# A change to a kernel

A Trainium2 kernel in Tile. Each change is traced through the code before it is run; then its result is given, and at the end why.

## The reference

~~~python
import numpy as np
def setup_inputs():
    batch, seq, hidden, n_heads = (16, 512, 768, 12)
    head_dim = hidden // n_heads
    return {'x': np.random.randn(batch, seq, hidden).astype(np.float32), 'weight': np.random.randn(hidden, hidden).astype(np.float32), 'cos': np.random.randn(seq, head_dim).astype(np.float32), 'sin': np.random.randn(seq, head_dim).astype(np.float32), 'n_heads': n_heads}
def reference(x: np.ndarray, weight: np.ndarray, cos: np.ndarray, sin: np.ndarray, n_heads: int) -> np.ndarray:
    batch, seq, hidden = x.shape
    head_dim = hidden // n_heads
    y = np.matmul(x, weight)
    y = y.reshape(batch, seq, n_heads, head_dim)
    y1, y2 = (y[..., :head_dim // 2].copy(), y[..., head_dim // 2:].copy())
    cos_exp = cos[np.newaxis, :, np.newaxis, :].copy()
    sin_exp = sin[np.newaxis, :, np.newaxis, :].copy()
    cos1, cos2 = (cos_exp[..., :head_dim // 2].copy(), cos_exp[..., head_dim // 2:].copy())
    sin1, sin2 = (sin_exp[..., :head_dim // 2].copy(), sin_exp[..., head_dim // 2:].copy())
    out1 = y1 * cos1 - y2 * sin1
    out2 = y2 * cos2 + y1 * sin2
    out = np.concatenate([out1, out2], axis=-1)
    return out.reshape(batch, seq, hidden).astype(np.float32)
import numpy as _np_drawn
_drawn = setup_inputs
def setup_inputs():
    _np_drawn.random.seed(54217700)
    return _drawn()
~~~

## The kernel

This version passes the check below.

~~~python
from contextlib import ExitStack
import numpy as np
import concourse.bass as bass
import concourse.tile as tile
from concourse import mybir
from concourse.bass import ds, ts
from concourse._compat import with_exitstack
FP32 = mybir.dt.float32
FP16 = mybir.dt.float16
MULT = mybir.AluOpType.mult
ADD = mybir.AluOpType.add
class Flow:
    def __init__(self, nc, tc):
        self.nc, self.tc = nc, tc
        self.eng = {
            "pe": nc.tensor, "dve": nc.vector, "act": nc.scalar,
            "pool": nc.gpsimd, "sp": nc.sync,
        }
        self.sems, self.count, self.known = {}, {}, {}
        self.wrote, self.readby = {}, {}
        self.seen = {e: {} for e in self.eng}
    def sem(self, name):
        if name not in self.sems:
            self.sems[name] = self.tc.alloc_semaphore("f_" + name)
            self.count[name] = 0
        return self.sems[name]
    def do(self, e, make, reads=(), writes=(), dma=None, tick=True, after=0):
        need = {}
        for k in reads:
            for s, v in self.wrote.get(k, {}).items():
                need[s] = max(need.get(s, 0), v)
        for k in writes:
            for d in (self.wrote, self.readby):
                for s, v in d.get(k, {}).items():
                    need[s] = max(need.get(s, 0), v)
        if e == "pe":
            need.pop("pe", None)
            if after:
                need["pe"] = after
        waits = self.settle(e, need)
        for s, v in waits[:-1]:
            self.eng[e].wait_ge(self.sem(s), v)
        i = make(self.eng[e])
        if waits:
            s, v = waits[-1]
            i.wait_op(self.sem(s), v, "sem-ge")
        name, step = (dma, 16) if dma else (e, 1)
        self.sem(name)
        at = self.count[name] + step
        if tick or dma:
            i.then_inc(self.sems[name], step)
            self.count[name] = at
            self.known[name, at] = dict(self.seen[e])
        for k in reads:
            d = self.readby.setdefault(k, {})
            d[name] = max(d.get(name, 0), at)
        for k in writes:
            self.wrote[k] = {name: at}
            self.readby[k] = {}
        return i
    def settle(self, e, need):
        seen = self.seen[e]
        left = [(s, v) for s, v in need.items() if seen.get(s, 0) < v]
        out = []
        for s, v in left:
            if any(
                (t, u) != (s, v) and self.known.get((t, u), {}).get(s, 0) >= v
                for t, u in left
            ):
                continue
            out.append((s, v))
        for s, v in left:
            seen[s] = max(seen.get(s, 0), v)
            for t, u in self.known.get((s, v), {}).items():
                seen[t] = max(seen.get(t, 0), u)
        return out
    def finish(self, e, keys):
        need = {}
        for k in keys:
            for d in (self.wrote, self.readby):
                for s, v in d.get(k, {}).items():
                    need[s] = max(need.get(s, 0), v)
        for s, v in self.settle(e, need):
            self.eng[e].wait_ge(self.sem(s), v)
@with_exitstack
def kernel_body(
    ctx: ExitStack,
    tc: tile.TileContext,
    x: bass.AP,
    weight: bass.AP,
    cos: bass.AP,
    sin: bass.AP,
    n_heads: int,
    out: bass.AP,
):
    ctx.enter_context(tc.tile_critical(no_gpsimd_drain=True))
    nc = tc.nc
    f = Flow(nc, tc)
    do = f.do
    P = nc.NUM_PARTITIONS
    B, S, H = x.shape
    NH = int(n_heads)
    D = H // NH
    HD = D // 2
    R = 32
    NQ = P // R
    NT = H // (2 * P)
    SB = S // P
    QB = 4
    NG = B * SB // QB
    NTILE = QB * NG
    CHUNKS = [(t, e) for t in range(NT) for e in range(2)]
    LAST = NG - 1
    BLOCKS = {}
    for g in range(2, 15):
        BLOCKS[g, 1] = "act" if BLOCKS else "sp"
    def sbuf(name, shape, dt):
        return nc.alloc_sbuf_tensor(name, shape, dt).ap()
    NX, NB, NC, NCP, NXT, NXP, NOV = 10, 4, 5, 2, 8, 4, 4
    ident = sbuf("ident", [P, P], FP16)
    cold = sbuf("cold", [P, 512], FP16)
    sin_sb = sbuf("sin_sb", [P, SB, D], FP32)
    csn = sbuf("csn", [P, 2, SB, D], FP32)
    w_raw = sbuf("w_raw", [P, NT, 2, H], FP32)
    w_sb = sbuf("w_sb", [P, NT, 2, H], FP16)
    w_un = sbuf("w_un", [P, NT, 2, H], FP16)
    xs_b = [sbuf(f"xs{i}", [P, H], FP32) for i in range(NX)]
    xb_b = [sbuf(f"xb{i}", [P, 2 * H], FP32) for i in range(NB)]
    xc_b = [sbuf(f"xc{i}", [P, H], FP16) for i in range(NC)]
    xd_b = [sbuf(f"xd{i}", [P, 2 * H], FP16) for i in range(NCP)]
    xt_b = [sbuf(f"xt{i}", [P, NT, 2, P], FP16) for i in range(NXT)]
    xp_b = [sbuf(f"xp{i}", [P, 2 * H], FP16) for i in range(NXP)]
    tq_mem = sbuf("tq", [P, 6144], FP32)
    w_flat = w_raw.rearrange("p t e n -> p (t e n)")
    W_HOME = [f"wr{t}{h}{u}" for t, h in CHUNKS for u in (0, 1)]
    def products(at, n, lo, hi):
        mem, base, name = (tq_mem, at, "tq") if at < 6144 else (w_flat, at - 6144, "tw")
        keys = {f"{name}{c // 256}" for j in range(2)
                for c in range(base + j * n + lo, base + j * n + hi, 256)}
        v = mem[:, base : base + 2 * n].rearrange("p (j n) -> p j n", j=2)
        return v[:, :, lo:hi], sorted(keys)
    HOMES0, HOMES, HOMESL = (0, 1024, 3072, 4096), (6144, 0, 3072), (0, 1024, 2048, 3072, 4096, 5120)
    ov_b = [sbuf(f"ov{i}", [P, QB * H], FP32) for i in range(NOV)]
    py = nc.alloc_psum_tensor("py", [P, 6 * 512], FP32).ap()
    pt2 = nc.alloc_psum_tensor("pt", [P, 2, 512], FP32).ap()
    pt_b = [pt2[:, i] for i in range(2)]
    HP = P // 2
    def ring(name, n, state={}):
        k = state.get((id(f), name), 0)
        state[id(f), name] = k + 1
        return k % n
    def copy(e, o, i_):
        return lambda eng: (
            eng.copy(out=o, in_=i_) if e == "act" else eng.tensor_copy(out=o, in_=i_)
        )
    def where(i):
        g, s = divmod(i, QB)
        return QB * (g // SB) + s, g % SB
    def pair_of(i):
        return i // QB, (i % QB) // 2
    def is_block(i):
        return pair_of(i) in BLOCKS
    xs, xc, xT = {}, {}, {}
    def load(i, e="sp"):
        b, r = where(i)
        k = ring("xs", NX)
        xs[i] = k
        do(e, lambda eng: eng.dma_start(
            out=xs_b[k], in_=x[b].rearrange("(p r) h -> r p h", r=SB)[r]),
            writes=[f"xs{k}"], dma=f"xs{k}")
    def load_quarter(gh, q):
        g, h = gh
        b, r = where(g * QB + 2 * h + q // 2)
        src = x[b].rearrange("(j a r) (q k) -> r q a j k", r=SB, a=R, q=2)[r, q % 2]
        k = xs[gh] = sorted(BLOCKS).index(gh) % NB
        e = BLOCKS[gh] if q > 1 else "sp"
        dst = xb_b[k].rearrange("p (j k) -> p j k", j=4)
        do(e, lambda eng: eng.dma_start(out=dst[ts(q, R)], in_=src),
           writes=[f"xb{k}q{q}"], dma=f"xb{k}{e}")
    wv = weight.rearrange("(m u t e) n -> t e u m n", u=2, t=NT, e=2)
    def load_w(c, e="sp"):
        t, h = c
        for u in range(2):
            do(e, lambda eng: eng.dma_start(out=w_raw[ts(u, HP), t, h], in_=wv[t, h, u]),
               writes=[f"wr{t}{h}{u}"], dma=f"w{t}{h}")
    def cast_w(c, e):
        t, h = c
        do(e, copy(e, w_sb[:, t, h], w_raw[:, t, h]),
           reads=[f"wr{t}{h}0", f"wr{t}{h}1"], writes=[f"w{t}{h}"])
    def cast(i, e):
        k = xs[i]
        c = ring("xc", NC)
        xc[i] = c
        do(e, copy(e, xc_b[c].rearrange("p (t u m e) -> p t u m e", t=NT, u=2, e=2),
                   xs_b[k].rearrange("p (m u t e) -> p t u m e", t=NT, u=2, e=2)),
           reads=[f"xs{k}"], writes=[f"xc{c}"])
    def turn(i, e):
        c = xc[i]
        k = ring("pt", 2)
        z = ring("xt", NXT)
        src = xc_b[c].rearrange("p (t m e) -> p t e m", t=NT, e=2)
        pt = pt_b[k].bitcast(FP16)[:, 0:H].rearrange("p (t e m) -> p t e m", t=NT, e=2)
        for t, h in CHUNKS:
            do("pe", lambda eng: eng.transpose(pt[:, t, h, :], src[:, t, h, :], ident),
               reads=[f"xc{c}", "ident"], writes=[f"pt{k}"], tick=(t, h) == CHUNKS[-1])
        do(e, copy(e, xt_b[z], pt), reads=[f"pt{k}"], writes=[f"xt{z}"])
        xT[i] = (lambda t, h: xt_b[z][:, t, h, :], f"xt{z}")
    def turn_rows(i, e):
        c = xc[i]
        z = ring("xt", NXT)
        src = xc_b[c].rearrange("p (t m e) -> p t e m", t=NT, e=2)
        pts = [pt_b[r].bitcast(FP16)[:, 0 : H // 2].rearrange(
            "p (t e m) -> p t e m", t=NT, e=2) for r in range(2)]
        for t, h in CHUNKS:
            for r in range(2):
                rows = ts(r, HP)
                do("pe", lambda eng: eng.transpose(
                    pts[r][:, t, h, :], src[rows, t, h, :], ident[rows, rows]),
                    reads=[f"xc{c}", "ident"], writes=[f"pt{r}"], tick=(t, h) == CHUNKS[-1])
        do(e, copy(e, xt_b[z].rearrange("p t e (r m) -> p r (t e) m", r=2),
                   pt2.bitcast(FP16)[:, :, 0 : H // 2].rearrange("p r (c m) -> p r c m", m=HP)),
           reads=["pt0", "pt1"], writes=[f"xt{z}"])
        xT[i] = (lambda t, h: xt_b[z][:, t, h, :], f"xt{z}")
    def cast_pair(gh, e="act"):
        k = xs[gh]
        c = ring("xd", NCP)
        xc[gh] = c
        do(e, copy(e, xd_b[c].rearrange("p (t j e) -> p t j e", t=2 * NT, e=2),
                   xb_b[k].rearrange("p (j t e) -> p t j e", t=2 * NT, e=2)),
           reads=[f"xb{k}q{q}" for q in range(NQ)], writes=[f"xd{c}"])
    def turn_pair(gh):
        g, h = gh
        z = ring("xp", NXP)
        dst = xp_b[z].bitcast(FP32)
        c = xc[gh]
        src, rd = xd_b[c].bitcast(FP32), [f"xd{c}"]
        v = xp_b[z].rearrange("p (t m e) -> p t e m", t=2 * NT, e=2)
        do("dve", lambda eng: eng.transpose(out=dst, in_=src), reads=rd, writes=[f"xp{z}"])
        xT[gh] = v, f"xp{z}"
    def mirror(u, t):
        do("dve", lambda eng: eng.tensor_copy(
            out=w_un[ts(1 - u, HP), t], in_=w_sb[ts(u, HP), t]),
            reads=[f"w{t}{h}" for h in (0, 1)], writes=[f"v{u}{t}"])
    def units(g):
        if g < LAST:
            cut = [2560] if g == LAST - 1 else []
            at = [0, 512, 1536, 2048] + cut + [3072]
            return [(c, z, py[:, c:z], [f"ps{b}" for b in range(c // 512, z // 512)], "pool")
                    for c, z in zip(at, at[1:])]
        u = [(c, c + 512, py[:, c : c + 512], [f"ps{c // 512}"], "pool")
             for c in range(0, 2048, 512)]
        if g == LAST:
            for k, (home, bank) in enumerate([
                (py[:, 2048:2304], "ps4"), (py[:, 2560:2816], "ps5"),
                (pt_b[0][:, 0:256], "pt0"), (pt_b[1][:, 0:256], "pt1"),
            ]):
                c = 2048 + 256 * k
                u.append((c, c + 256, home, [bank], "pool" if k < 1 else "dve"))
        return u
    def pieces(g, s):
        out_, lo = [], s * H
        for c0, c1, ps, banks, _ in units(g):
            step = 512 if len(banks) > 1 else c1 - c0
            for k, b in enumerate(banks):
                a, z = max(lo, c0 + k * step), min(lo + H, c0 + (k + 1) * step)
                if a < z:
                    out_.append((a, z, ps[:, a - c0 : z - c0], b))
        return out_
    def mm_piece(i, piece, c, start, stop, tick):
        g, s = divmod(i, QB)
        a, z, ps, bank = piece
        get, key = xT[i]
        t, h = c
        do("pe", lambda eng: eng.matmul(
            ps, get(t, h), w_sb[:, t, h, a - s * H : z - s * H], start=start, stop=stop),
            reads=[key, f"w{t}{h}"], writes=[bank], tick=tick)
    LAG = 1024
    closed = {}
    def walk(pair, r):
        g, h = gh = divmod(pair, 2)
        i, lo, rows = pair * 2, h * 1536, ts(r, HP)
        if gh in BLOCKS:
            plan = ([("only", [(0, 512)]), ("close", [(512, 768)])] if r == 0 else
                    [("open", [(768, 1024)]), ("only", [(1024, 1536)])])
        else:
            wide = [[(0, 512)], [(512, 768), (768, 1024)], [(1024, 1536)]]
            plan = [("close" if (k == 2) == (r == 0) else "open", wide[k])
                    for k in ((0, 1, 2) if r == 0 else (2, 0, 1))]
        for mode, parts in plan:
            for a, z in parts:
                s, cols, bank = a // H, z - a, (lo + a) // 512
                n0 = a - s * H
                if gh in BLOCKS:
                    v, key = xT[gh]
                    todo = []
                    for t in range(2 * NT):
                        own = (t < NT) == (r == 0)
                        u, tt = t // NT, t % NT
                        for c in range(2):
                            w = (w_sb if own else w_un)[rows, tt, c, n0 : n0 + cols]
                            wk = f"w{tt}{c}" if own else f"v{1 - r}{tt}"
                            todo.append((v[rows, t, c, :], w, [key, wk]))
                else:
                    get, key = xT[i + s]
                    todo = [(get(t, c)[rows], w_sb[rows, t, c, n0 : n0 + cols], [key, f"w{t}{c}"])
                            for t, c in CHUNKS]
                for n, (x_, w_, keys) in enumerate(todo):
                    begin, end = n == 0, n == len(todo) - 1
                    yield cols, (g, bank, py[:, lo + a : lo + z], x_, w_, keys,
                                 mode != "close" and begin and (a, z) == parts[0],
                                 mode == "close" and begin,
                                 end, end and (a, z) == parts[-1], mode)
    def one(g, bank, ps, x_, w_, keys, start, handed, ends, last, mode):
        after = closed[g, bank] if handed else 0
        do("pe", lambda eng: eng.matmul(
            ps, x_, w_, start=start, stop=mode != "open" and last, skip_group_check=True),
            reads=keys, writes=[f"ps{bank}"], tick=ends, after=after)
        if last and mode == "open":
            closed[g, bank] = f.count["pe"]
        elif last:
            ready.setdefault(g, set()).add(bank)
    ready, roped = {}, set()
    lines = [[], []]
    at = [0, LAG]
    def both(upto):
        while True:
            n = [(at[r], r) for r in (0, 1) if lines[r]]
            if not n or min(n)[0] >= upto:
                return
            r = min(n)[1]
            cols, what = lines[r].pop(0)
            at[r] += cols
            one(*what)
            g = what[0]
            for u in units(g):
                k = g, u[0]
                if k not in roped and {b for b in range(u[0] // 512, u[1] // 512)} <= ready.get(g, set()):
                    roped.add(k)
                    rope(g, u)
    ov_of = {}
    late, tq_of = [], [0]
    def rope(g, u):
        c0, c1, ps, banks, adder = u
        w, r = c1 - c0, g % SB
        nh = w // D
        whole = 0 < g < LAST - 1 and (g, c0 // 1536) != (LAST - 2, 1)
        if adder == "dve":
            k = len(late)
            tq, keys = xs_b[k][:, 0 : 2 * w].rearrange("p (j n) -> p j n", j=2), [f"xs{k}"]
        elif 0 < g < LAST:
            lo = c0 % 1536
            if lo == 0:
                tq_of[0] = HOMES[ring("tq", len(HOMES))]
            tq, keys = products(tq_of[0], 1536, lo, lo + w)
            if tq_of[0] >= 6144:
                keys = keys + W_HOME
        else:
            homes = HOMESL if g else HOMES0
            tq, keys = products(homes[ring(f"tq{g}", len(homes))], w, 0, w)
        do("dve", lambda eng: eng.tensor_tensor(
            out=tq.rearrange("p j (h d) -> p j h d", d=D),
            in0=ps.rearrange("p (h d) -> p h d", d=D)
            .unsqueeze(1).broadcast_to((P, 2, nh, D)),
            in1=csn[:, :, r, :].unsqueeze(2).broadcast_to((P, 2, nh, D)),
            op=MULT), reads=banks + ["csn"], writes=keys)
        if g not in ov_of:
            ov_of[g] = ring("ov", NOV)
        o = ov_of[g]
        if whole:
            if c0 % 1536 == 0:
                return
            c0, w = c0 - 512, 1536
            tq, keys = products(tq_of[0], 1536, 0, 1536)
        def add():
            do(adder, lambda eng: eng.tensor_tensor(
                out=ov_b[o][:, ds(c0, w)].rearrange("p (h t d) -> p h t d", t=2, d=HD),
                in0=tq[:, 0].rearrange("p (h t d) -> p h t d", t=2, d=HD),
                in1=tq[:, 1].rearrange("p (h t d) -> p h t d", t=2, d=HD)[:, :, ::-1, :],
                op=ADD), reads=[q for q in keys if q not in W_HOME], writes=[f"ov{o}c{c}" for c in range(c0, c1, 64)])
        if adder == "dve":
            late.append(add)
        else:
            add()
    def store(g, c0, c1, e):
        o = ov_of[g]
        b, r = where(g * QB)
        s0, s1 = c0 // H, -(-c1 // H)
        dst = out.rearrange("b (p r) h -> r p b h", r=SB)[r, :, b + s0 : b + s1]
        src = ov_b[o].rearrange("p (b h) -> p b h", b=QB)[:, s0:s1]
        if (c1 - c0) % H:
            dst = dst[:, 0, c0 - s0 * H : c1 - s0 * H]
            src = src[:, 0, c0 - s0 * H : c1 - s0 * H]
        do(e, lambda eng: eng.dma_start(out=dst, in_=src),
           reads=[f"ov{o}c{c}" for c in range(c0, c1, 64)], dma=f"ov{o}_{c0}")
    do("dve", lambda eng: eng.memset(cold, 0.0), writes=["cold"])
    do("pool", lambda eng: eng.memset(ident, 0.0), writes=["ident"])
    do("pool", lambda eng: eng.affine_select(
        out=ident, in_=ident, compare_op=mybir.AluOpType.not_equal, fill=1.0,
        base=0, pattern=[[-1, P]], channel_multiplier=1), writes=["ident"])
    order = [0, 1, "w0", 2, "w1", "w2", 3, "w3", "w4", "w5"]
    for k in order:
        if isinstance(k, int):
            load(k)
        else:
            load_w(CHUNKS[int(k[1])])
    do("sp", lambda eng: eng.dma_start(
        out=csn[:, 0], in_=cos.rearrange("(p r) d -> p r d", r=SB)), writes=["cos"], dma="cos")
    do("sp", lambda eng: eng.dma_start(
        out=sin_sb, in_=sin.rearrange("(p r) d -> p r d", r=SB)), writes=["sin"], dma="sin")
    fetch, quarters = [], []
    soon = sorted(BLOCKS)
    for i in range(QB, NTILE):
        if soon and i >= soon[0][0] * QB + 2 * soon[0][1] - 4:
            quarters += [(soon[0], q) for q in range(NQ) if q < 2 or BLOCKS[soon[0]] == "sp"]
            soon.pop(0)
        if not is_block(i):
            fetch.append(i)
            if quarters:
                fetch.append(quarters.pop(0))
        elif quarters and quarters[0][0] == pair_of(i):
            fetch.append(quarters.pop(0))
    fetched = [0]
    xs_used, xb_used = [0], [0]
    xs_sent, xb_sent = [4], [0]
    def pump():
        while fetched[0] < len(fetch):
            j = fetch[fetched[0]]
            if isinstance(j, int):
                if xs_sent[0] - xs_used[0] >= NX:
                    return
                load(j)
                xs_sent[0] += 1
            else:
                if j[1] == 0:
                    if xb_sent[0] - xb_used[0] >= NB:
                        return
                    xb_sent[0] += 1
                load_quarter(*j)
            fetched[0] += 1
    WARM = 12
    warmed = [0]
    def warm(k):
        for _ in range(k):
            b = warmed[0] % 6
            do("pe", lambda eng: eng.matmul(
                py[:, ts(b, 512)], cold[:, 0:P], cold, start=True, stop=warmed[0] < WARM - 6),
                reads=["cold"], writes=[f"ps{b}"], tick=False)
            warmed[0] += 1
    def mm0(i, c):
        last = c == CHUNKS[-1]
        ps = pieces(0, i)
        for p in ps:
            a, z, _, bank = p
            stop = last and (z % 512 == 0)
            mm_piece(i, p, c, False, stop, tick=last or p is ps[-1])
    def castx(i, e):
        cast(i, e)
        xs_used[0] += 1
    U0 = units(0)
    warm(9)
    castx(0, "act")
    turn(0, "dve")
    castx(1, "act")
    warm(3)
    turn(1, "dve")
    castx(2, "act")
    cast_w(CHUNKS[0], "dve")
    for i in (0, 1):
        mm0(i, CHUNKS[0])
    turn(2, "act")
    castx(3, "act")
    for c in CHUNKS[1:3]:
        cast_w(c, "dve")
        for i in (0, 1):
            mm0(i, c)
    for c in CHUNKS[:2]:
        mm0(2, c)
    turn(3, "act")
    mm0(2, CHUNKS[2])
    for c in CHUNKS[3:5]:
        cast_w(c, "dve")
        for i in (0, 1, 2):
            mm0(i, c)
    cast_w(CHUNKS[5], "dve")
    do("dve", lambda eng: eng.tensor_copy(
        out=csn[:, 1, :, 0:HD], in_=sin_sb[:, :, HD:D]), reads=["sin"], writes=["csn1"])
    do("dve", lambda eng: eng.tensor_scalar_mul(
        out=csn[:, 1, :, HD:D], in0=sin_sb[:, :, 0:HD], scalar1=-1.0),
        reads=["sin", "csn1", "cos"], writes=["csn"])
    assert not quarters
    pump()
    rows_on = [False]
    state = {"cast": 4, "turn": 4, "bturn": 0}
    pairs = sorted(BLOCKS)
    def casts(upto, most=NTILE):
        while state["cast"] < min(upto, NTILE) and most > 0:
            most -= 1
            i = state["cast"]
            state["cast"] += 1
            if not is_block(i):
                castx(i, "act")
            elif i % 2 == 0:
                cast_pair(pair_of(i))
                xb_used[0] += 1
            pump()
    def turns(upto, most=NTILE):
        while state["turn"] < min(upto, NTILE) and most > 0:
            i = state["turn"]
            state["turn"] += 1
            if not is_block(i):
                most -= 1
                (turn_rows if rows_on[0] else turn)(i, "act")
    def bturns(upto):
        while state["bturn"] < len(pairs):
            gh = pairs[state["bturn"]]
            if gh[0] * QB + 2 * gh[1] >= upto:
                return
            turn_pair(gh)
            state["bturn"] += 1
    stores = {}
    for g in range(LAST):
        for h in (0, 2):
            i = QB * (g + 1) + h
            q = (g, h * H, (h + 2) * H, "act")
            if g < 3:
                i += g + 1
            elif g < LAST - 4:
                i += QB
            elif g < LAST - 2:
                i = QB * (LAST - 2) + 2 * (g - LAST + 4) + h // 2
            else:
                q = q[:3] + ("sp",)
            stores.setdefault(i, []).append(q)
    pieces_at = {}
    for n, (g, h) in enumerate(pairs):
        if BLOCKS[g, h] == "act":
            for q, lead in ((2, 10), (3, 9)):
                pieces_at.setdefault(g * QB + 2 * h - lead, []).append(((g, h), q))
    C_AHEAD, T_AHEAD, B_AHEAD = 5, 3, 4
    for i in (0, 1):
        mm0(i, CHUNKS[5])
    rope(0, U0[0])
    rope(0, U0[1])
    mm0(2, CHUNKS[5])
    rope(0, U0[2])
    casts(6)
    for c in CHUNKS[:3]:
        mm0(3, c)
    turns(5)
    for c in CHUNKS[3:5]:
        mm0(3, c)
    turns(6)
    mm0(3, CHUNKS[5])
    rope(0, U0[3])
    casts(8)
    for i in range(QB, NTILE):
        g, s = divmod(i, QB)
        us = units(g)
        done_to = (s + 1) * H
        rows_on[0] = QB <= i < QB * LAST - 1
        if g < LAST:
            if s % 2 == 0:
                for r in range(2):
                    lines[r].extend(walk(i // 2, r))
            for n in range(1, 4):
                both((i - QB) * 4608 + n * 1536)
                if n == 1 and i > QB:
                    turns(i + T_AHEAD, 1)
        if i == QB * LAST:
            both(NTILE * 4608)
        for p in pieces(g, s) if g == LAST else ():
            a, z, _, bank = p
            for c in CHUNKS:
                mm_piece(i, p, c, c == CHUNKS[0], c == CHUNKS[-1],
                         tick=c == CHUNKS[-1])
            for u in us:
                if u[1] == z:
                    rope(g, u)
        bturns(i + B_AHEAD)
        turns(i + 1 + (T_AHEAD if i > QB else 2), 1)
        if i - QB - 1 in range(6):
            mirror((i - QB - 1) % 2, (i - QB - 1) // 2)
        casts(i + 1 + (C_AHEAD if i > QB else 4), 1 + i % 2)
        for piece in pieces_at.get(i, ()):
            load_quarter(*piece)
        for q in stores.get(i, ()):
            store(*q)
        if g == LAST:
            if s == 2:
                store(g, 0, H, "sp")
            if s == 3:
                store(g, H, 2 * H, "act")
    nc.gpsimd.drain()
    store(LAST, 2 * H, 2048, "sp")
    store(LAST, 2048, 3 * H, "act")
    for k, add in enumerate(late):
        c = 3 * H + 256 * k
        add()
        store(LAST, c, c + 256, "act" if k == 1 else "sp")
    f.finish("sp", [f"ov{o}c{c}" for o in range(NOV) for c in range(0, QB * H, 64)])
_INS = ['x', 'weight', 'cos', 'sin', 'n_heads']
_OUTS = [((16, 512, 768), 'float32')]
_NUMBERS = {'n_heads': 12}
def kernel(**inputs):
    import numpy as _np
    import concourse.bacc as _bacc
    import concourse.tile as _tile
    from concourse import mybir as _mybir
    from concourse.bass_utils import run_bass_kernel_spmd as _run
    nc = _bacc.Bacc("TRN2", target_bir_lowering=False, num_devices=1)
    arrays, args = {}, []
    for name in _INS:
        if name in _NUMBERS:
            args.append(_NUMBERS[name])
            continue
        a = _np.ascontiguousarray(inputs[name])
        if a.dtype.kind in "iu":
            a = a.astype(_np.int64)
        arrays[f"in_{name}_dram"] = a
        args.append(nc.dram_tensor(f"in_{name}_dram", a.shape, _mybir.dt.from_np(a.dtype), kind="ExternalInput").ap())
    for i, (shape, dtype) in enumerate(_OUTS):
        dt = _mybir.dt.from_np(_np.dtype(dtype))
        args.append(nc.dram_tensor(f"out_{i}_dram", shape, dt, kind="ExternalOutput").ap())
    with _tile.TileContext(nc) as tc:
        kernel_body(tc, *args)
    r = _run(nc, [arrays], core_ids=[0])
    got = tuple(r.results[0][f"out_{i}_dram"] for i in range(len(_OUTS)))
    return got[0]
~~~

## The check

Each version is built for the chip and then run in the instruction-level simulator with its race detector on. The run must end, and the outputs must be finite and agree with the reference within bounds. A version can fail by a data race, a semaphore race, a deadlock, NaN or inf, wrong values, a read of memory that it has not written, or a refusal by the build. The simulator fills memory that was never written with NaN and refuses most reads of bytes that still belong to an earlier tile. Tile gives a tile its slot at its first write; tiles of one tag take their slots in the order in which the code first writes them, while other ready work may be reordered; a deadlock over slots is found when the kernel is built.

## Change 1, to the kernel above

~~~diff
--- before.py
+++ after.py
@@ -112,7 +112,7 @@
     CHUNKS = [(t, e) for t in range(NT) for e in range(2)]
     LAST = NG - 1
     BLOCKS = {}
-    for g in range(2, 15):
+    for g in range(3, 15):
         BLOCKS[g, 1] = "act" if BLOCKS else "sp"
     def sbuf(name, shape, dt):
         return nc.alloc_sbuf_tensor(name, shape, dt).ap()
@@ -237,10 +237,12 @@
         v = xp_b[z].rearrange("p (t m e) -> p t e m", t=2 * NT, e=2)
         do("dve", lambda eng: eng.transpose(out=dst, in_=src), reads=rd, writes=[f"xp{z}"])
         xT[gh] = v, f"xp{z}"
-    def mirror(u, t):
-        do("dve", lambda eng: eng.tensor_copy(
-            out=w_un[ts(1 - u, HP), t], in_=w_sb[ts(u, HP), t]),
-            reads=[f"w{t}{h}" for h in (0, 1)], writes=[f"v{u}{t}"])
+    def mirror():
+        for u in range(2):
+            do("sp", lambda eng: eng.dma_start(
+                out=w_un[ts(1 - u, HP)].rearrange("p t e n -> p (t e n)"),
+                in_=w_sb[ts(u, HP)].rearrange("p t e n -> p (t e n)")),
+                reads=[f"w{t}{h}" for t, h in CHUNKS], writes=[f"v{u}"], dma=f"v{u}")
     def units(g):
         if g < LAST:
             cut = [2560] if g == LAST - 1 else []
@@ -298,7 +300,7 @@
                         u, tt = t // NT, t % NT
                         for c in range(2):
                             w = (w_sb if own else w_un)[rows, tt, c, n0 : n0 + cols]
-                            wk = f"w{tt}{c}" if own else f"v{1 - r}{tt}"
+                            wk = f"w{tt}{c}" if own else f"v{1 - r}"
                             todo.append((v[rows, t, c, :], w, [key, wk]))
                 else:
                     get, key = xT[i + s]
@@ -408,11 +410,13 @@
     do("sp", lambda eng: eng.dma_start(
         out=sin_sb, in_=sin.rearrange("(p r) d -> p r d", r=SB)), writes=["sin"], dma="sin")
     fetch, quarters = [], []
-    soon = sorted(BLOCKS)
+    soon, soon_mirror = sorted(BLOCKS), sorted(BLOCKS)[0][0] * QB + 2
     for i in range(QB, NTILE):
         if soon and i >= soon[0][0] * QB + 2 * soon[0][1] - 4:
             quarters += [(soon[0], q) for q in range(NQ) if q < 2 or BLOCKS[soon[0]] == "sp"]
             soon.pop(0)
+        if i == soon_mirror:
+            fetch.append("mirror")
         if not is_block(i):
             fetch.append(i)
             if quarters:
@@ -425,7 +429,9 @@
     def pump():
         while fetched[0] < len(fetch):
             j = fetch[fetched[0]]
-            if isinstance(j, int):
+            if j == "mirror":
+                mirror()
+            elif isinstance(j, int):
                 if xs_sent[0] - xs_used[0] >= NX:
                     return
                 load(j)
@@ -578,8 +584,6 @@
                     rope(g, u)
         bturns(i + B_AHEAD)
         turns(i + 1 + (T_AHEAD if i > QB else 2), 1)
-        if i - QB - 1 in range(6):
-            mirror((i - QB - 1) % 2, (i - QB - 1) // 2)
         casts(i + 1 + (C_AHEAD if i > QB else 4), 1 + i % 2)
         for piece in pieces_at.get(i, ()):
             load_quarter(*piece)
~~~

### Trace

1. The diff, hunk by hunk.
   - `BLOCKS` now starts at g=3: (3,1) is "sp" and (4,1)..(14,1) are "act". Pair (2,1), tokens 10 and 11, becomes ordinary. This touches the xs, xc, xt, xb, xd and xp rings.
   - `mirror()` is now two SBUF-to-SBUF DMAs on sp, reading `w_sb` and writing `w_un`, under keys and semaphores `v0` and `v1`.
   - `walk` reads key `v{1 - r}` instead of `v{1 - r}{tt}`.
   - `fetch` gains the entry "mirror" at i = 3*4+2 = 14.
   - `pump` dispatches that entry.
   - Six DVE mirror copies leave the main loop.

2. Do the new keys name the bytes that are read? For u=0 the DMA writes `w_un[ts(1, HP)]`, partitions 64..127, under v0. For u=1 it writes 0..63 under v1. In `walk`, r=0 reads rows 0..63 under `v{1 - r}` = v1, and r=1 reads 64..127 under v0. These match. Each DMA covers 3*2*768 = 4608 fp16 per partition, so every tt, c and column range is filled.

3. When is the mirror emitted? Before the first `pump()`, `castx` ran four times, so `xs_used` is 4 and `xs_sent` is 4. `fetch` begins with 4..9, then 10, q0, 11, q1, 12, q2, 13, q3 of (3,1), then "mirror". Block (3,1) enters `quarters` at i >= 14-4 = 10, and as an "sp" block it brings four quarters.
   - Loads 4..13 raise `xs_sent` to 14, and 14-4 = 10 stops only the next integer load.
   - q3 passes, because its `j[1]` is not 0, and "mirror" follows in the same first pump.
   - Would an unwritten key give an empty wait? `cast_w(CHUNKS[5], "dve")` stands before `pump()`, as do the other five casts. All six `w{t}{h}` keys therefore hold a dve count, and `do` makes sp wait for the largest one.

4. Is that DVE wait proof that the casts have landed? The increment is `i.then_inc` on each cast itself, so it marks completion. The waited count is that of the sixth cast, and DVE is a strict FIFO per the Trainium skill's page on PSUM. The earlier five casts are covered by their place before it and by the counting semaphore. No later line writes `w_sb`; `products` reuses `w_raw`, a separate buffer.

5. Do the readers wait? The DMA's `do` sets `wrote["v0"] = {"v0": 16}`, and likewise v1. The first block matmul with a non-own weight has t >= NT for r=0, with keys `[key, "v1"]`, so PE waits v1 >= 16. For r=1, t < NT reads v0. Each semaphore receives one increment of 16 in the whole program. The Trainium skill's DMA page says only the full 16 means all data landed, and that is the value waited on. No second DMA can supply part of the count. This closes both the data and the semaphore question.

6. Is the operand legal? Both sides are fp16, dim 0 is 64 partitions, and the rearranged rest is one contiguous 9216-byte run. There is no cast and no PSUM, so the HWDGE limits on casting are not met. The descriptor count is tiny.

7. Can sp stall for ever on the mirror? sp holds the loads, weights, cos and sin in front of it. DVE reaches cast 5 with only those weights, the PE transposes and act casts of tokens 0 and 1; their loads also precede. Load 13 goes to xs slot 3 and waits on `castx(3)` on act, which depends on load 3 only. Nothing needed lies behind the mirror on sp.

8. Tokens 10 and 11 are now ordinary: are they cast and turned in time?
   - Before the loop, casts reach 7 and turns reach 5.
   - i=4: turn 6, cast 8. i=5: turns 7 and 8, casts 9 and 10. i=6: turn 9, cast 11. i=7: turn 10, cast 12. i=8: turn 11, cast 13. i=9: turn 12, cast of pair (3,1). i=10: turn 13.
   - The walk over 10 and 11 is emitted at i=10, after both turns.

9. Does a ring overwrite a tile whose readers are not yet emitted, so Flow would miss them?
   - xc has 5 slots: cast 10 replaces token 5, turned before the loop; cast 11 replaces 6, turned at i=4; cast 12 replaces 7 and cast 13 replaces 8, both turned at i=5.
   - xt has 8 slots: turn 10 replaces token 2 and turn 11 token 3, whose `mm0` calls precede the loop. Turn 12 at i=9 replaces token 4, whose walk spans 9216 per line plus 1024 lag and ends in i=6. Turn 13 replaces token 5, of the same pair.
   - All earlier readers are recorded, so the waits exist.

10. The block inputs. (3,1) has all four quarters from the first pump, each bumping `xb0sp`; `cast_pair` at i=9 waits for 64. (4,1) gets q2 and q3 on act at i = 18-10 = 8 and 9, into slot 1, which no earlier block uses; q0 and q1 follow loads 16 and 17. `bturns` reaches (3,1) at i=11, before its walk at 14. The last block, 58, queues two quarters at i=54, drained after 56 and 57, so `assert not quarters` holds.

11. PSUM for (2,1) as an ordinary pair: banks 3, 4 and 5. On line 0 the "close" of bank 5 starts at offset 6144, after line 1's "open" of it ended at 1024+3072 = 4096. On line 1 the "close" of bank 3 starts at 4096, after line 0 left it at 3072. `closed[g, bank]` is therefore set, and `after` makes PE wait, keeping the two row tiles apart in a bank. Bank 3 is ready at 7168 and bank 5 at 9216, so the unit at 1536 ropes before the one at 2048, as `tq_of` requires.

12. The removed DVE copies carried waits only for `w` keys DVE itself wrote; Flow recomputes the remaining waits from counts. No fault has been found. The riskiest new access is the PE read of `w_un`, closed by `writes=[f"v{u}"], dma=f"v{u}"` together with `wk = ... f"v{1 - r}"`. The forecast is a pass.

Verdict before the run: it passes the check (chance of passing: 94 in 100).

### Result

The version passed the check. It also gave the right result on a Trainium2 chip.

## Why change 1 passed

A near version failed with a data race:

~~~text
RaceCondition: Serialization hazard (Pool instruction with Q7 core 0 reading SBUF partitions 64-79 then Pool instruction with Q7 core 4 reading SBUF partitions 64-79): the earlier instruction is Pool instruction #19 and engine Pool is only synchronized with Pool instructions through #7 when the current instruction issues; two Q7 cores both reading, or both writing, the same 16 SBUF partitions at the same time can corrupt data and hang the Pool engine (seen on trn2 hardware). Make the Pool engine wait for the earlier instruction's completion before it issues the current one.
Earlier instruction:
[cut]
~~~

From that version to this one (the hunks that bear on the fault; 4 others are left out):

~~~diff
--- before.py
+++ after.py
@@ -188,5 +188,4 @@
         do(e, copy(e, w_sb[:, t, h], w_raw[:, t, h]),
            reads=[f"wr{t}{h}0", f"wr{t}{h}1"], writes=[f"w{t}{h}"])
-        mirror(c)
     def cast(i, e):
         k = xs[i]
@@ -239,10 +238,10 @@
         do("dve", lambda eng: eng.transpose(out=dst, in_=src), reads=rd, writes=[f"xp{z}"])
         xT[gh] = v, f"xp{z}"
-    def mirror(c):
-        t, h = c
+    def mirror():
         for u in range(2):
-            do("pool", lambda eng: eng.tensor_copy(
-                out=w_un[ts(1 - u, HP), t, h], in_=w_sb[ts(u, HP), t, h]),
-                reads=[f"w{t}{h}"], writes=[f"v{u}{t}{h}"])
+            do("sp", lambda eng: eng.dma_start(
+                out=w_un[ts(1 - u, HP)].rearrange("p t e n -> p (t e n)"),
+                in_=w_sb[ts(u, HP)].rearrange("p t e n -> p (t e n)")),
+                reads=[f"w{t}{h}" for t, h in CHUNKS], writes=[f"v{u}"], dma=f"v{u}")
     def units(g):
         if g < LAST:
@@ -302,5 +301,5 @@
                         for c in range(2):
                             w = (w_sb if own else w_un)[rows, tt, c, n0 : n0 + cols]
-                            wk = f"w{tt}{c}" if own else f"v{1 - r}{tt}{c}"
+                            wk = f"w{tt}{c}" if own else f"v{1 - r}"
                             todo.append((v[rows, t, c, :], w, [key, wk]))
                 else:
~~~

The copy into `w_un` crosses partition halves, so its engine and its waits decide the case. Here it is two sp DMAs. All six `cast_w` calls stand before the first `pump()`, so `reads=[f"w{t}{h}" for t, h in CHUNKS]` makes sp wait for the last cast. Each DMA raises its own semaphore once, by 16, through `dma=f"v{u}"`, and PE waits for it through `wk`. The Trainium skill's DMA page says that only the full 16 means all data landed.

The near version ran `do("pool", lambda eng: eng.tensor_copy(` on `w_sb[ts(u, HP), t, h]`. With u=1 the source starts at partition 64, so Q7 core 0 reads 64-79. A Pool instruction over 128 partitions from 0 gives those to core 4. The pair is likely a u=1 copy followed by a `rope` add; the message names only #19 and the cores. `Flow` makes waits from shared keys, and two reads, or unrelated keys, produce none, so Pool was synchronized only through #7. The rule, two cores on the same 16 partitions, comes from the message.

With the copies off Pool, its compute left is the `ident` set-up and the adds, all over 128 partitions from 0, so each core keeps its own 16.

The trace in hindsight. The forecast was right. Steps 2 to 5 decided it: key, emission after the casts, and a full 16 per semaphore. One false step, 7: `castx(3)` "depends on load 3 only". On act it follows `turn(2, "act")`, whose PE transposes follow `mm0` on chunk 0, which needs the chunk 0 cast. Those loads still precede the mirror on sp, so the conclusion stands. Step 11 leaves out bank 4, ready at 10240, which the unit at 2048 also needs; its order still holds. The pass settles, in the simulator, the rings of steps 8 and 9 and the bank order of step 11; the chip result was right too. No step rested on left-out lines.

To carry over. When a partition-shifting copy changes engine, check for Pool which Q7 core reads each 16 partitions, counted from the operand's start, against its Pool neighbours even where both only read; for a DMA, check that its sources are written before it is emitted and that readers wait for the full 16.
